# A change to a kernel

A Trainium2 kernel in Tile for eight cores. Each change is traced through the code before it is run; then its result is given, and at the end why.

## The inputs

From the reference program:

~~~python
D_MODEL = 1024
BATCH = 1
SEQ = 256
DEPTH = 2
HEAD_DIM = 64
N_HEADS = D_MODEL // HEAD_DIM
D_MIX = N_HEADS * HEAD_DIM
H_A = N_HEADS // 2
H_B = N_HEADS - H_A
H_C = N_HEADS // 2
H_D = N_HEADS - H_C
D_FF = 256 * ((8 * D_MODEL + 3 * 256 - 1) // (3 * 256))
FFN_RES_WEIGHT = 0.5
Q_BLOCK = 128
MOBA_BLOCK = 256
MOBA_TOPK = 3
MOBA_Q_BLOCK = 64
DILATED_BRANCHES = ((128, 1), (512, 4), (2048, 16))
ROPE_THETA = 10000.0
RMS_EPS = 1e-6
N_EVEN = (DEPTH + 1) // 2
N_ODD = DEPTH // 2
kernel_name = 'hybrid_sb_moba_fox_dilated_macaron'
_drawn_inputs = setup_float32
def setup_float32(seed: int = 0) -> dict:
    key = jax.random.key(0)
    ks = jax.random.split(key, 20)
    def normal(k, shape, scale):
        return jax.random.normal(k, shape, jnp.float32) * scale
    def gain(k, shape):
        return 1.0 + 0.02 * jax.random.normal(k, shape, jnp.float32)
    return {
        'x': normal(ks[0], (BATCH, SEQ, D_MODEL), 1.0),
        'norm_ffn1': gain(ks[1], (DEPTH, D_MODEL)),
        'ffn1_w_gate': normal(ks[2], (DEPTH, D_MODEL, D_FF), D_MODEL ** -0.5),
        'ffn1_w_up': normal(ks[3], (DEPTH, D_MODEL, D_FF), D_MODEL ** -0.5),
        'ffn1_w_down': normal(ks[4], (DEPTH, D_FF, D_MODEL), D_FF ** -0.5),
        'norm_mix': gain(ks[5], (DEPTH, D_MODEL)),
        'w_in_ab': normal(ks[6], (N_EVEN, D_MODEL, 3 * D_MIX), D_MODEL ** -0.5),
        'g_q_b': gain(ks[7], (N_EVEN, HEAD_DIM)),
        'g_k_b': gain(ks[8], (N_EVEN, HEAD_DIM)),
        'w_in_cd': normal(ks[9], (N_ODD, D_MODEL, 3 * D_MIX + H_C), D_MODEL ** -0.5),
        'b_f': normal(ks[10], (N_ODD, H_C), 0.1),
        'g_q_c': gain(ks[11], (N_ODD, HEAD_DIM)),
        'g_k_c': gain(ks[12], (N_ODD, HEAD_DIM)),
        'g_q_d': gain(ks[13], (N_ODD, HEAD_DIM)),
        'g_k_d': gain(ks[14], (N_ODD, HEAD_DIM)),
        'w_out': normal(ks[15], (DEPTH, D_MIX, D_MODEL), D_MIX ** -0.5),
        'norm_ffn2': gain(ks[16], (DEPTH, D_MODEL)),
        'ffn2_w_gate': normal(ks[17], (DEPTH, D_MODEL, D_FF), D_MODEL ** -0.5),
        'ffn2_w_up': normal(ks[18], (DEPTH, D_MODEL, D_FF), D_MODEL ** -0.5),
        'ffn2_w_down': normal(ks[19], (DEPTH, D_FF, D_MODEL), D_FF ** -0.5),
    }
def setup_float32(seed=0):
    import zlib
    import numpy as np
    out = dict(_drawn_inputs(seed))
    spreads = {}
    factors = {'norm_ffn1': 4.433,
     'norm_mix': 3.46,
     'g_q_b': 8.0,
     'g_k_b': 8.0,
     'b_f': 6.388,
     'g_q_c': 21.405,
     'g_k_c': 22.801,
     'g_q_d': 8.0,
     'g_k_d': 8.0,
     'norm_ffn2': 5.673}
    for name, (base, spread) in spreads.items():
        noise = np.random.default_rng([zlib.crc32(name.encode()), seed]).standard_normal(out[name].shape)
        drawn = base * np.exp(spread * noise) if base else spread * noise
        out[name] = __import__('jax').numpy.asarray(drawn.astype(out[name].dtype))
    for name, factor in factors.items():
        out[name] = (out[name] * factor).astype(out[name].dtype)
    return out
def setup_inputs():
    return {k: jnp.asarray(v).astype(jnp.bfloat16) for k, v in setup_float32(0).items()}
~~~

## The kernel

This version passes the check below. Lines that stand in the diff are not repeated here, as marked.

~~~python
import numpy as np
import ml_dtypes
import concourse.bass as bass
from concourse import mybir
ALL = ("core_a", "core_b", "hbm")
BF = mybir.dt.bfloat16
F16 = mybir.dt.float16
F32 = mybir.dt.float32
ACT = mybir.ActivationFunctionType
ALU = mybir.AluOpType
AX = mybir.AxisListType
EPS = 1e-6
NEG = -1.0e30
HSC = 1.0 / 16.0
GROUPS = [list(range(8))]
def input_shard_spec():
    return {
        "ffn1_w_gate": (None, None, ALL),
        "ffn1_w_up": (None, None, ALL),
        "ffn1_w_down": (None, None, ALL),
        "ffn2_w_gate": (None, None, ALL),
        "ffn2_w_up": (None, None, ALL),
        "ffn2_w_down": (None, None, ALL),
        "norm_mix": (None, ALL),
        "norm_ffn2": (None, ALL),
        "w_out": (None, None, ALL),
        "b_f": (None, ALL),
    }
def _tables():
    i = np.arange(128)
    ident = np.eye(128)
    tri = (i[:, None] <= i[None, :]).astype(np.float64)
    causal = np.where(i[None, :] <= i[:, None], 0.0, NEG)
    strict = np.where(i[None, :] < i[:, None], 0.0, NEG)
    def mult(d):
        m = (d <= 128).astype(int) + ((d % 4 == 0) & (d <= 512)) + ((d % 16 == 0) & (d <= 2048))
        return np.where(d >= 0, m, 0)
    d_diag = i[:, None] - i[None, :]
    lm = [np.where(mult(d) > 0, np.log(np.maximum(mult(d), 1)), NEG) for d in (128 + d_diag, d_diag)]
    hi = [m.astype(ml_dtypes.bfloat16).astype(np.float64) for m in lm]
    lo = [np.where(m < -1.0, 0.0, m - h) for m, h in zip(lm, hi)]
    b = np.concatenate([ident, tri, causal, strict, hi[0], hi[1], lo[0], lo[1]], axis=1)
    inv = 1.0 / (10000.0 ** (np.arange(0, 64, 2, dtype=np.float32) / 64))
    ang = np.arange(256, dtype=np.float32)[:, None] * inv[None, :].astype(np.float32)
    cos, sin = np.cos(ang), np.sin(ang)
    cs = np.concatenate([cos, cos, -sin, sin], axis=1).reshape(2, 128, 128).transpose(1, 0, 2)
    return b.astype(ml_dtypes.bfloat16), np.ascontiguousarray(cs.astype(np.float32))
def kernel(tc, ins, outs):
    nc = tc.nc
    btab, cstab = _tables()
    btab_d = nc.inline_tensor(btab, name="btab")
    cs_d = nc.inline_tensor(cstab, name="cstab")
    x_in, out = ins["x"][0], outs[0][0]
    with tc.sbuf_pool(name="cst", bufs=1) as cst, tc.sbuf_pool(name="wp", bufs=3) as wp, \
            tc.sbuf_pool(name="wk", bufs=2) as wk, tc.psum_pool(name="pp", bufs=1) as pp:
        def T(shape, dt, name):
# ... lines 57 to 83 stand in the diff
        ones_c = T([128, 1], BF, "ones_c")
        nc.vector.memset(ones_c[:], 1.0 / 1024.0)
        ones_f = T([128, 128], F32, "ones_f")
        nc.vector.memset(ones_f[:], 1.0)
        one_t = T([128, 1], F32, "one_t")
        nc.vector.memset(one_t[:], 1.0)
        mhalf = T([128, 4], F32, "mhalf")
        nc.vector.memset(mhalf[:], -0.5)
        zer = T([128, 256], F32, "zer")
        nc.gpsimd.memset(zer[:], 0.0)
        nge = [T([128, (h + 1) * 128 + 1], F32, f"cum{h}") for h in range(2)]
        qk5 = [T([128, 5, 64], F32, f"qk5{h}") for h in range(2)]
        for h in range(2):
            nc.gpsimd.memset(qk5[h][:, 1, :], 0.0)
# ... lines 98 to 120 stand in the diff
                    load(g[:, k:k + 2, s, 0:352], srcs[s][:, k:k + 2, :])
            dsrc = ins[f"{nm}_w_down"][l].rearrange("(r j) n -> j r n", j=352)
            dm = dsrc[0:336].rearrange("(p c) r n -> p r c n", c=3)
            dv = d[:].rearrange("p r (c n) -> p r c n", c=3)
            for k in range(0, 8, 2):
# ... lines 126 to 132 stand in the diff
            src = ins[nm][0].rearrange("(r p) c -> p r c", p=128)
            for t in range(3):
                for s in range(2):
                    col = pid * 64 + (t * 1024 + s * 512)
                    at = (2 * t + s) * 64 + (nf if t == 2 else 0)
                    load(w[:, :, at:at + 64], src[:, :, bass.ds(col, 64)])
            if nf:
                load(w[:, :, 256:257], src[:, :, bass.ds(pid + 3072, 1)])
            return w
        def load_out(l):
            w = cst.tile([128, 8, 128], BF, name=f"wo{l}")
# ... lines 144 to 169 stand in the diff
            def __getattr__(self, op):
# ... lines 171 to 177 stand in the diff
                        us = (66 + n * (2 if op == "tensor_tensor_scan" else 1)) / 960.0
                    elif self.key == "S":
# ... lines 180 to 185 stand in the diff
        class Event:
# ... lines 187 to 235 stand in the diff
        gb = T([128, 385], F32, "gb")
        CG, SG = {}, {}
        ev_own, ev_rope = [Event(), Event()], Event()
        def own_slice(h):
            ps = bank([128, 128], BF)
            P.transpose(ps, xo_r[:, h, :], ident)
            yield
            xcur[h] = T([128, 128], F32, f"x0_{h}")
            S.copy(xcur[h][:], ps)
            order.set(ev_own[h])
        def rope_tables():
            V.tensor_copy(id16[:], ident)
            V.tensor_scalar(nid16[:], ident, -1.0, None, op0=ALU.mult)
            gps = bank([128, 385], F32)
            P.matmul(gps, ones_r[:], grow[:], start=True, stop=True)
            yield
            S.copy(gb[:], gps)
            yield
            V.tensor_scalar(gb[:, 64:128], gb[:, 64:128], 8.0, None, op0=ALU.mult)
            V.tensor_scalar(gb[:, 256:384], gb[:, 256:384], 8.0, None, op0=ALU.mult)
            for l in range(2):
                g = gb[:, 0:128].rearrange("p (j d) -> p j d", j=2) if l == 0 else \
                    gb[:, 128:384].rearrange("p (j s d) -> p j s d", j=2, s=2)[:, :, 1, :]
                ga = g.rearrange("p j (a d) -> p j a d", a=2)
                for h in range(2):
                    yield
                    CG[l, h] = T([128, 2, 64], F32, f"cg{l}{h}")
                    SG[l, h] = T([128, 2, 64], F32, f"sg{l}{h}")
                    V.tensor_tensor(CG[l, h][:], g, cs[:, h, 0:64].unsqueeze(1).to_broadcast([128, 2, 64]), op=ALU.mult)
                    V.tensor_tensor(SG[l, h][:].rearrange("p j (a d) -> p j a d", a=2), ga[:, :, ::-1, :],
                                    cs[:, h, 64:128].rearrange("p (a d) -> p a d", a=2).unsqueeze(1).to_broadcast([128, 2, 2, 32]),
# ... lines 267 to 273 stand in the diff
            used = [0]
            def gather(dst, src, ev=None, pat="R p f -> S p R f"):
                sem = cc.sems[used[0]]
                used[0] += 1
                inc = cc.remote_dma_broadcast_einops(dst, src, remote_sem=sem, repeat=pat)
                cc.wait_inc(sem, inc, acquire=[dst])
                return order.set(ev or Event(), LAT)
            def power(ss, n, name):
# ... lines 282 to 318 stand in the diff
                M = 118
                tu = W([128, 2, 128], F32, "tu", 3)
                th = W([128, 128], F32, "th", 3)
                if c == 2:
                    V.tensor_tensor(tu[0:M, 0, :], gu[0:M, 0, :], rr[0:M], op=ALU.mult)
                else:
                    V.tensor_tensor(tu[0:M], gu[0:M], rr[0:M].unsqueeze(1).to_broadcast([M, 2, 128]), op=ALU.mult)
                order.set(ev_free)
                if f == 3 and (h, c) == (0, 0):
                    yield tables["back"]
                yield
                S.activation(th[0:M], tu[0:M, 0, :], ACT.Tanh, scale=0.5)
                if c == 2:
                    V.tensor_tensor(tu[0:M, 1, :], gu[0:M, 1, :], rr[0:M], op=ALU.mult)
                    if (h, f) == (1, 2):
                        order.set(tables["tanh"])
                yield
                V.scalar_tensor_tensor(th[0:M], th[0:M], 1.0, tu[0:M, 0, :], op0=ALU.add, op1=ALU.mult)
                hs = W([128, 128], F16, "hs", 6)
# ... lines 338 to 364 stand in the diff
                    for c in range(3):
                        for s in range(2):
                            for k in range(8):
# ... lines 368 to 388 stand in the diff
                for t in range(2):
                    S.activation(jk[:], p4[:, t, 1, :], ACT.Square, accum_out=sh[:, t:t + 1])
                yield
                if l == 0:
                    V.tensor_scalar(sh[:], sh[:], se[:], None, op0=ALU.add)
                    yield
                    G.tensor_tensor(rs[:], sh[:], mhalf[:, 0:2], op=ALU.pow)
                else:
                    yield tables["log"]
                    yield ev_c
                    rl = W([128, 4], F32, "rl")
                    S.activation(rl[:], sh[:], ACT.Ln, bias=se[:])
                    S.activation(rs[:], rl[:], ACT.Exp, scale=-0.5)
                order.set(ev_rs)
            def forget_gate(h, qs, rcol, ev_nl):
                fb = W([128, 1], F32, "fb")
                V.scalar_tensor_tensor(fb[:], qs[:, 256:257], rcol[:], gb[:, 384:385], op0=ALU.mult, op1=ALU.add)
                yield
                fa = W([128, 1], F32, "fa")
                S.activation(fa[:], fb[:], ACT.Abs)
                yield tables["log"]
                fe = W([128, 1], F32, "fe")
                S.activation(fe[:], fa[:], ACT.Exp, scale=-1.0)
                fl = W([128, 1], F32, "fl")
                S.activation(fl[:], fe[:], ACT.Ln, bias=one_t[:])
                fm = W([128, 1], F32, "fm")
                V.tensor_scalar(fm[:], fb[:], 0.0, None, op0=ALU.min)
                yield
                nl = T([128, 1], F32, f"nl{h}")
                V.tensor_tensor(nl[:], fl[:], fm[:], op=ALU.subtract)
                nlf[h] = nl
                order.set(ev_nl)
            def switch_table(name, after, ev):
                yield after
                nc.scalar.preload_act_table_set(name)
                order.use("S", 1.3)
                order.set(ev)
            def rotated(l, h, p5, m2, ev):
                G.tensor_tensor(m2[:].rearrange("p t (a d) -> p t a d", a=2), p5[:, :, 1, ::-1, :],
                                SG[l, h][:].rearrange("p t (a d) -> p t a d", a=2), op=ALU.mult)
                order.set(ev)
                yield
            def weights(h, l, s, z, ev_s, ops, done):
                nb = h + 1
                N = nb * 128
                zf = z.rearrange("p b k -> p (b k)")
                e = W([128, nb, 128], F16, f"pe{s}")
                ef = e[:].rearrange("p b k -> p (b k)")
                if l == 0 and s == 0:
                    th = W([128, N], F32, f"sth{h}", 1)
                    S.activation(th[:], zf, ACT.Tanh, scale=0.0625)
                    yield
                    V.tensor_scalar(th[:], th[:], -0.5, 0.5, op0=ALU.mult, op1=ALU.add)
                    cu = nge[h]
                    V.tensor_tensor_scan(cu[:, N - 1::-1], th[:, N - 1::-1], zer[:, 0:N], 1.0, op0=ALU.mult, op1=ALU.add)
                    V.scalar_tensor_tensor(ef, th[:], 1.0, cu[:, 1:N + 1], op0=ALU.subtract, op1=ALU.mult)
                    dg = nid16
                else:
                    nm = W([128, 1], F32, f"nm{s}")
                    V.reduce_max(nm[:], zf, axis=AX.X, negate=True)
                    yield
                    sm = W([128, 1], F32, f"sm{s}")
                    S.activation(ef, zf, ACT.Exp, bias=nm[:], accum_out=sm[:])
                    if (l, h, s) == (1, 1, 0):
                        order.set(tables["exp"])
                    yield
                    rc = W([128, 1], F32, f"rc{s}")
# ... lines 456 to 489 stand in the diff
                p5 = qs[:, 0:256].rearrange("p (t s a d) -> p t s a d", t=2, s=2, a=2)
                ns = 2 * l + 2
                sh, rs = W([128, ns], F32, f"sh{l}"), W([128, ns], F32, f"rs{l}")
                ev_c, ev_rs, ev_m2, ev_nl = Event(), Event(), Event(), Event()
                m1, m2 = W([128, 2, 2, 64], F32, "m1"), W([128, 2, 64], F32, "m2")
                q5 = qk5[h]
                order.start(head_scale(l, h, p4, sh, se, rs, ev_c, ev_rs))
                order.start(rotated(l, h, p5, m2, ev_m2))
                if l == 1:
                    sq2 = W([128, 2, 64], F32, "sq2")
                    V.tensor_tensor(sq2[:], p4[:, :, 0, :], p4[:, :, 0, :], op=ALU.mult)
                    V.reduce_sum(sh[:, 2:4], sq2[:], axis=AX.X)
                    order.set(ev_c)
                    order.start(forget_gate(h, qs, rcol, ev_nl))
                else:
                    V.tensor_scalar(q5[:, 0:4:3, :], p4[:, :, 0, :], rcol[:], None, op0=ALU.mult)
                V.tensor_tensor(m1[:, :, 1, :], p4[:, :, 1, :], CG[l, h][:], op=ALU.mult)
                if l == 1:
                    gcv = gb[:, 128:384].rearrange("p (t s d) -> p t s d", t=2, s=2)[:, :, 0, :]
                    V.tensor_tensor(m1[:, :, 0, :], p4[:, :, 0, :], gcv, op=ALU.mult)
                v = T([128, 128], F16, f"v{l}{h}")
                vv[l, h] = v
                V.tensor_scalar(v[:], qs[:, 256 + nf:384 + nf], rcol[:], None, op0=ALU.mult)
                yield ev_m2
                V.tensor_tensor(m1[:, :, 1, :], m1[:, :, 1, :], m2[:], op=ALU.add)
                yield ev_rs
# ... lines 516 to 522 stand in the diff
                    P.transpose(pt[:, n, :], q5f[:, at:at + 128], identf[:])
                yield
                qkT = T([128, 3, 128], F32, f"qkT{l}{h}")
                S.copy(qkT[:], pt)
                qT, kT[l, h] = (qkT[:, 2, :], qkT[:, 0, :]), qkT[:, 1, :]
                order.used.clear()
                z = [bank([128, nb, 128], F32) for _ in range(2)]
                first = [True, True]
                def mm(s, b, lhs, rhs):
                    P.matmul(z[s][:, b, :], lhs, rhs, start=first[s], stop=True, skip_group_check=True)
                    first[s] = False
                order_s = (0, 1) if l == 0 else (1, 0)
                for s in (1, 0):
                    if l == 1 and s == 1:
                        for b in range(nb):
                            m = 5 if b == h else 4
                            mm(s, b, ident, bt[:, m, :])
                            mm(s, b, ident, bt[:, m + 2, :])
# ... lines 541 to 547 stand in the diff
                    if l == 1 and s == 0:
                        yield ev_nl
                        for j in range(nb):
                            for b in range(j, nb):
                                mm(0, b, nlf[j][:].to_broadcast([128, 128]), trif[:] if b == j else ones_f[:])
# ... lines 553 to 603 stand in the diff
~~~

## The check

Each version is built for the chip and then run in the instruction-level simulator with its race detector on. The run must end, and the outputs must be finite and agree with the reference within bounds. A version can fail by a data race, a semaphore race, a deadlock, NaN or inf, wrong values, a read of memory that it has not written, or a refusal by the build. The simulator fills memory that was never written with NaN and refuses most reads of bytes that still belong to an earlier tile. Tile gives a tile its slot at its first write; tiles of one tag take their slots in the order in which the code first writes them, while other ready work may be reordered; a deadlock over slots is found when the kernel is built.

## Change 1, to the kernel above

~~~diff
--- before.py
+++ after.py
@@ -57,27 +57,28 @@
             return cst.tile(shape, dt, name=name)
         def W(shape, dt, name, bufs=2):
             return wk.tile(shape, dt, name=name, bufs=bufs)
-        xg = [[T([128, 8, 130], F16, f"xg{i}_{h}") for h in range(2)] for i in range(5)]
+        xg = [[T([128, 8, 128], F16, f"xg{i}_{h}") for h in range(2)] for i in range(5)]
+        sg = [[T([128, 8, 1], F32, f"sg{i}_{h}") for h in range(2)] for i in range(5)]
         og = [[T([128, 8, 128], F16, f"og{i}_{h}") for h in range(2)] for i in range(2)]
         hg = [[[T([128, 8, 128], F16, f"hg{i}_{h}_{c}") for c in range(3)] for h in range(2)] for i in range(4)]
         yg = [T([128, 8, 128], BF, f"yg{h}") for h in range(2)]
-        shared = [t[:] for grp in (xg, og) for pair in grp for t in pair] + [t[:] for t in yg]
+        shared = [t[:] for grp in (xg, sg, og) for pair in grp for t in pair] + [t[:] for t in yg]
         shared += [t[:] for f in hg for pair in f for t in pair]
         nc.scalar.preload_act_table_set("exp_and_others")
         bt = T([128, 8, 128], BF, "bt")
         xr = wp.tile([128, 8, 384], BF, name="wdn")[:].rearrange("p a b -> p (a b)")[:, 0:2048].rearrange("p (h c) -> p h c", h=2)
         xo_r = T([128, 2, 128], BF, "xo_r")
-        rows = T([13, 128], BF, "rows")
+        rows = T([8, 128], BF, "rows")
+        rows2 = T([5, 128], BF, "rows2")
         grow = T([1, 385], BF, "grow")
         cs = T([128, 2, 128], F32, "cs")
+        nc.scalar.dma_start(out=rows[:], in_=ins["norm_ffn1"][0].rearrange("(r c) -> r c", r=8))
         nc.sync.dma_start(out=xr[:, 0, :], in_=x_in[0:128, :])
         nc.scalar.dma_start(out=bt[:, 0, :], in_=btab_d[:, 0:128])
         nc.sync.dma_start(out=xr[:, 1, :], in_=x_in[128:256, :])
-        nc.scalar.dma_start(out=rows[0:8, :], in_=ins["norm_ffn1"][0].rearrange("(r c) -> r c", r=8))
         pid = nc.sync.partition_id()
-        nc.scalar.dma_start(out=rows[9:11, :], in_=ins["norm_mix"][:, :])
-        nc.scalar.dma_start(out=rows[11:13, :], in_=ins["norm_ffn2"][:, :])
-        nc.sync.dma_start(out=rows[8:9, :], in_=ins["norm_ffn1"][1:2, bass.ds(pid * 128, 128)])
+        nc.scalar.dma_start(out=rows2[1:3, :], in_=ins["norm_mix"][:, :])
+        nc.scalar.dma_start(out=rows2[3:5, :], in_=ins["norm_ffn2"][:, :])
         ident = bt[:, 0, :]
         ones_r = T([1, 128], BF, "ones_r")
         nc.vector.memset(ones_r[:], 1.0)
@@ -98,23 +99,25 @@
             nc.vector.memset(nge[h][:, (h + 1) * 128:(h + 1) * 128 + 1], 1.0)
         ss0 = [T([128, 1], F32, f"ss0_{h}") for h in range(2)]
         loads = []
-        free = 14
+        free = 15
         def load(out_ap, in_ap):
             ld = nc.sync.dma_start(out=out_ap, in_=in_ap)
             if len(loads) >= free:
-                depth = 3 if len(loads) < free + 8 else 2
+                depth = 2
                 tc.add_manual_dep(ld.ins, loads[-depth].ins.name,
                                   mybir.DependencyInfo(mybir.DependencyClass.Sync, mybir.DependencyReason.DATA),
                                   reason="pace weight loads")
             loads.append(ld)
         def load_ffn(nm, l):
-            g = wp.tile([128, 8, 2, 354], BF, name="wgu")
+            gf = wp.tile([128, 16 * 354 + 32], BF, name="wgu")
+            g = gf[:, 0:16 * 354].rearrange("p (k s n) -> p k s n", k=8, s=2)
             if (nm, l) == ("ffn1", 1):
                 for h in range(2):
                     nc.scalar.activation(g[:, 2 * h:2 * h + 2, :, 0:256], xr[:, h, :].rearrange("p (a b c) -> p a b c", a=2, b=2),
                                          ACT.Square, scale=1.0 / 32.0, accum_out=ss0[h][:])
             d = wp.tile([128, 8, 384], BF, name="wdn")
             nc.vector.memset(g[:, :, :, 352:354], 0.0)
+            nc.vector.memset(gf[:, 16 * 354:], 0.0)
             srcs = [ins[f"{nm}_w_{s}"][l].rearrange("(r p) c -> p r c", p=128) for s in ("gate", "up")]
             for k in range(0, 8, 2):
                 for s in range(2):
@@ -126,7 +129,7 @@
                 load(dv[0:112, k:k + 2], dm[:, k:k + 2])
             load(dv[112:117], dsrc[336:351].rearrange("(p c) r n -> p r c n", c=3))
             load(dv[117:118, :, 0], dsrc[351:352])
-            return g, d
+            return gf, d
         def load_qkv(l):
             nm, nf = ("w_in_ab", 0) if l == 0 else ("w_in_cd", 1)
             w = cst.tile([128, 8, 384 + nf], BF, name=f"wq{l}")
@@ -144,26 +147,28 @@
             for s in range(2):
                 load(w[s * 64:(s + 1) * 64], ins["w_out"][l][s * 512:(s + 1) * 512, :].rearrange("(r p) c -> p r c", p=64))
             return w
+        NB = 5
+        junk = pp.tile([128, 512], F32, name="junk", bufs=1)
         def bank(shape, dt):
             n = int(np.prod(shape[1:]))
-            t = pp.tile([128, 512 if dt == F32 else 1024], dt, name="bank", bufs=6)[0:shape[0], 0:n]
+            t = pp.tile([128, 512 if dt == F32 else 1024], dt, name="bank", bufs=NB)[0:shape[0], 0:n]
             return t.rearrange("p (a b) -> p a b", a=shape[1]) if len(shape) == 3 else t
         w_ffn = {}
         w_ffn[0] = load_ffn("ffn1", 0)
         wq, wo = {}, {}
+        nc.sync.dma_start(out=rows2[0:1, :], in_=ins["norm_ffn1"][1:2, bass.ds(pid * 128, 128)])
         nc.sync.dma_start(out=xo_r[:], in_=x_in.rearrange("(h p) c -> p h c", h=2)[:, :, bass.ds(pid * 128, 128)])
-        nc.sync.dma_start(out=cs[:], in_=cs_d[:, :, :])
+        wq[0] = load_qkv(0)
         for n, nm in enumerate(("g_q_b", "g_k_b", "g_q_c", "g_q_d", "g_k_c", "g_k_d")):
             nc.sync.dma_start(out=grow[:, n * 64:(n + 1) * 64], in_=ins[nm][:, :])
         nc.sync.dma_start(out=grow[:, 384:385], in_=ins["b_f"][:, :])
-        wq[0] = load_qkv(0)
+        load(cs[:], cs_d[:, :, :])
         load(bt[:, 1:8, :], btab_d[:, 128:1024].rearrange("p (a c) -> p a c", a=7))
         wo[0] = load_out(0)
         w_ffn[1] = load_ffn("ffn2", 0)
         w_ffn[2] = load_ffn("ffn1", 1)
         wq[1] = load_qkv(1)
         wo[1] = load_out(1)
-        w_ffn[3] = load_ffn("ffn2", 1)
         class Engine:
             def __init__(self, key, eng):
                 self.key, self.eng = key, eng
@@ -171,7 +176,7 @@
                 def call(out, *args, **kw):
                     n = int(np.prod(out.shape[1:]))
                     if self.key == "P":
-                        us = n * (0.00235 if args[0].dtype == F32 else 0.0006)
+                        us = n * (0.00205 if args[0].dtype == F32 else 0.00053)
                     elif self.key == "V":
                         if op == "reduce_max" or op == "reduce_sum":
                             n = int(np.prod(args[0].shape[1:]))
@@ -180,6 +185,8 @@
                         us = 0.12 + n / 1200.0 + (0.1 if "accum_out" in kw else 0.0)
                     else:
                         us = 0.41 if n > 4 else 0.35 + 0.16 * n
+                    if self.key == "P":
+                        order.keep_warm()
                     order.use(self.key, us)
                     return getattr(self.eng, op)(out, *args, **kw)
                 return call
@@ -187,49 +194,82 @@
             t = None
         class Order:
             def __init__(self):
-                self.free, self.live, self.now, self.used, self.count = {}, [], 0.0, set(), 0
+                self.free, self.live, self.now, self.used, self.count, self.half = {}, [], 0.0, set(), 0, 0
             def use(self, key, us):
                 self.free[key] = max(self.free.get(key, 0.0), self.now) + us
                 self.used.add(key)
+            def keep_warm(self):
+                idle = self.now - self.free.get("P", self.now)
+                if idle > 0.2:
+                    for _ in range(min(int(idle * FILL / 0.06), 60)):
+                        nc.tensor.matmul(junk[:, 0:128], ident, ident, start=True, stop=True)
+                    self.free["P"] = self.now
             def done(self):
                 return max([self.now] + [self.free[k] for k in self.used]) + (0.12 if self.used else 0.0)
-            def start(self, gen, t=None):
+            def start(self, gen, t=None, half=None):
                 self.count += 1
-                self.live.append([self.done() if t is None else t, self.count, gen, None])
+                self.live.append([self.done() if t is None else t, self.half if half is None else half, self.count, gen, None, False])
             def set(self, ev, extra=0.0):
                 ev.t = self.done() + extra
                 return ev
+            def pe(self, ev=None):
+                return ("P", ev)
             def run(self):
                 while self.live:
-                    ready = [(max(e[0], e[3].t if e[3] else 0.0), e[1], e) for e in self.live if e[3] is None or e[3].t is not None]
-                    t, _, e = min(ready, key=lambda r: r[:2])
-                    self.now, self.used = t, set()
+                    best = None
+                    for e in self.live:
+                        if e[4] is not None and e[4].t is None:
+                            continue
+                        t = max(e[0], e[4].t) if e[4] else e[0]
+                        key = (max(t, self.free.get("P", 0.0)) if e[5] else t, e[1], e[2])
+                        if best is None or key < best[0]:
+                            best = (key, t, e)
+                    _, t, e = best
+                    self.now, self.used, self.half = t, set(), e[1]
                     try:
-                        w = next(e[2])
+                        w = next(e[3])
                     except StopIteration:
                         self.live.remove(e)
                         continue
                     e[0] = self.done()
-                    e[3] = w if isinstance(w, Event) else None
+                    e[5] = isinstance(w, tuple)
+                    e[4] = w[1] if e[5] else w
         order = Order()
         P, V, S, G = Engine("P", nc.tensor), Engine("V", nc.vector), Engine("S", nc.scalar), Engine("G", nc.gpsimd)
-        LAT = 1.75
-        ps = bank([128, 13], BF)
-        nc.tensor.transpose(ps, rows[:], ident[0:13, 0:13])
-        gains = T([128, 13], F32, "gains")
-        nc.vector.tensor_copy(gains[:], ps)
+        LAT, FILL = 1.75, 0.0
+        gains, gains2 = T([128, 8], F32, "gains"), T([128, 2, 5], F32, "gains2")
         identf = T([128, 128], F32, "identf")
-        nc.vector.tensor_copy(identf[:], ident)
+        ident8 = T([128, 128], F32, "ident8")
         xt = [T([128, 8, 128], F16, f"xt{h}") for h in range(2)]
+        ev_x, ev_rr0 = [Event(), Event()], [Event(), Event()]
+        rr0 = [W([128, 128], F32, "rr") for _ in range(2)]
         xcur = [None, None]
-        for h in range(2):
+        def first_gains():
+            ps = bank([128, 8], BF)
+            P.transpose(ps, rows[:], ident[0:8, 0:8])
+            yield
+            V.tensor_copy(gains[:], ps)
+            V.tensor_copy(identf[:], ident)
+        def later_gains():
+            ps = bank([128, 5], BF)
+            P.transpose(ps, rows2[:], ident[0:5, 0:5])
+            yield
+            V.tensor_copy(gains2[:, 0, :], ps)
+            V.tensor_scalar(gains2[:, 1, :], ps, 0.5 / HSC, None, op0=ALU.mult)
+            V.tensor_scalar(ident8[:], ident, 2.0 * HSC, None, op0=ALU.mult)
+        def prepare(h):
             for q in range(2):
                 ps = bank([128, 4, 128], BF)
                 for k in range(4):
-                    nc.tensor.transpose(ps[:, k, :], xr[:, h, (q * 4 + k) * 128:(q * 4 + k + 1) * 128], ident)
-                nc.vector.tensor_tensor(xt[h][:, q * 4:q * 4 + 4, :], ps,
-                                        gains[:, q * 4:q * 4 + 4].unsqueeze(2).to_broadcast([128, 4, 128]), op=ALU.mult)
-            nc.vector.tensor_scalar(ss0[h][:], ss0[h][:], EPS, None, op0=ALU.add)
+                    P.transpose(ps[:, k, :], xr[:, h, (q * 4 + k) * 128:(q * 4 + k + 1) * 128], ident)
+                yield
+                V.tensor_tensor(xt[h][:, q * 4:q * 4 + 4, :], ps,
+                                gains[:, q * 4:q * 4 + 4].unsqueeze(2).to_broadcast([128, 4, 128]), op=ALU.mult)
+                if q == 0:
+                    V.tensor_scalar(ss0[h][:], ss0[h][:], EPS, None, op0=ALU.add)
+            order.set(ev_x[h])
+            yield
+            yield from row_rstd(ss0[h][:], rr0[h], ev_rr0[h])
         trif = T([128, 128], F32, "trif")
         id16 = T([128, 128], F16, "id16")
         nid16 = T([128, 128], F16, "nid16")
@@ -267,7 +307,7 @@
                                     op=ALU.mult)
             order.set(ev_rope)
             S.copy(trif[:], bt[:, 1, :])
-        NX = 40
+        NX = 50
         ET = mybir.EngineType
         with tc.collective(replica_groups=GROUPS, shared_outs=shared, sems=NX) as cc, \
                 tc.manual_schedule(engines={ET.PE, ET.Activation, ET.DVE, ET.Pool}):
@@ -282,37 +322,45 @@
                 r = W([128, n], F32, name)
                 G.tensor_tensor(r[:], ss, mhalf[:, 0:n], op=ALU.pow)
                 return r
-            def col_ss(xgt):
+            def col_ss(sgt):
                 ss = W([128, 1], F32, "ss")
-                parts = xgt[:].rearrange("p r c -> p (r c)").bitcast(F32).rearrange("p (r c) -> p r c", r=8)[:, :, 64]
-                V.reduce_sum(ss[:], parts, axis=AX.X)
+                V.reduce_sum(ss[:], sgt[:].rearrange("p r c -> p (r c)"), axis=AX.X)
                 return ss
             def row_rstd(ss, rr, ev):
+                if isinstance(ss, tuple):
+                    yield ss[1]
+                    ss = col_ss(ss[0])[:]
+                    yield
                 pw = power(ss, 1, "pw")
                 yield
                 diag = W([128, 128], F32, "diag")
                 V.tensor_scalar(diag[:], identf[:], pw[:], None, op0=ALU.mult)
-                yield
+                yield order.pe()
                 ps = bank([128, 128], F32)
                 P.matmul(ps, ones_f[:], diag[:], start=True, stop=True)
                 yield
                 S.copy(rr[:], ps)
                 order.set(ev)
-            def add_to_x(h, ps, c):
-                xn = W([128, 128], F32, "xcur", 4)
-                V.scalar_tensor_tensor(xn[:], ps[:], c, xcur[h][:], op0=ALU.mult, op1=ALU.add)
-                xcur[h] = xn
-            def send_x(h, i, gcol):
+            def send_x(h, i, gcol, ps, c):
+                xs = W([128, 128], F16, "xs", 4)
                 sq = W([128, 128], BF, "sq")
-                S.activation(sq[:], xcur[h][:], ACT.Square)
-                xs = W([128, 130], F16, "xs", 4)
-                V.tensor_scalar(xs[:, 0:128], xcur[h][:], gains[:, gcol:gcol + 1], None, op0=ALU.mult)
+                V.tensor_scalar(xs[:], ps, gains2[:, 0 if c == 1.0 else 1, gcol:gcol + 1], None, op0=ALU.mult)
+                ev_x, ev_s = gather(xg[i][h][:], xs[:]), Event()
+                S.activation(sq[:], ps, ACT.Square, scale=c)
+                order.start(send_ss(h, i, sq, ps, c, ev_s))
+                yield order.pe(ev_x)
+                return ev_s
+            def send_ss(h, i, sq, px, c, ev):
                 yield
                 ps = bank([128, 1], F32)
                 P.matmul(ps, sq[:], ones_c[:], start=True, stop=True)
                 yield
-                V.tensor_scalar(xs[:, 128:130].bitcast(F32), ps, EPS / 8.0, None, op0=ALU.add)
-                yield gather(xg[i][h][:].bitcast(mybir.dt.uint16), xs[:].bitcast(mybir.dt.uint16))
+                sx = W([128, 1], F32, "sx", 4)
+                V.tensor_scalar(sx[:], ps, EPS / 8.0, None, op0=ALU.add)
+                gather(sg[i][h][:], sx[:], ev)
+                xn = W([128, 128], F32, "xcur", 4)
+                V.tensor_scalar(xn[:], px, c, None, op0=ALU.mult)
+                xcur[h] = xn
             tables = {}
             def tail(h, f, c, gu, rr, ev_rr, ev_free, ev_h):
                 yield ev_rr
@@ -338,27 +386,27 @@
                 V.scalar_tensor_tensor(hs[0:M], th[0:M], 0.5 * HSC, tu[0:M, 1, :], op0=ALU.mult, op1=ALU.mult)
                 gather(hg[f][h][c][0:M], hs[0:M], ev_h)
             def ffn(h, f, xt_ap, ss, last=False, kouter=False):
-                rr, ev_rr = W([128, 128], F32, "rr"), Event()
+                rr, ev_rr = (rr0[h], ev_rr0[h]) if f == 0 else (W([128, 128], F32, "rr"), Event())
                 ev_h, ev_free = [Event() for _ in range(3)], [Event() for _ in range(3)]
                 wg, wd = w_ffn[f]
                 gus = {}
                 def mm(c, s, k, start, stop):
                     if c not in gus:
                         gus[c] = bank([128, 2, 128], F32)
-                    P.matmul(gus[c][0:118, s, :], wg[:, k, s, c:c + 352:3], xt_ap[:, k, 0:128], start=start, stop=stop)
+                    P.matmul(gus[c][:, s, :], wg[:, (2 * k + s) * 354 + c:(2 * k + s) * 354 + c + 382:3], xt_ap[:, k, 0:128], start=start, stop=stop)
                 def spawn(c):
                     order.start(tail(h, f, c, gus[c], rr, ev_rr, ev_free[c], ev_h[c]))
-                if ss is None:
-                    ss = col_ss(xt_ap)
-                    yield
-                order.start(row_rstd(ss[:], rr, ev_rr))
+                if ss is not None:
+                    order.start(row_rstd(ss, rr, ev_rr))
+                if f == 0:
+                    yield ev_x[h]
                 if kouter:
                     for k in range(8):
-                        for c in range(3):
-                            for s in range(2):
+                        for s in range(2):
+                            for c in range(3):
                                 mm(c, s, k, k == 0 and s == 0, k == 7 and s == 1)
-                        order.free["P"] = 5.5 + 0.75 * k
                         yield
+                        order.now = max(order.now, 5.7 + 1.1 * ((k + 1) // 2))
                     for c in range(3):
                         spawn(c)
                 else:
@@ -368,21 +416,21 @@
                                 mm(c, s, k, k == 0, k == 7)
                             if s == 1:
                                 spawn(c)
-                            yield
+                            yield order.pe()
                 ps = pp.tile([128, 512], F32, name="y", bufs=2)[:, 0:128]
+                if f == 0:
+                    yield ev_own[h]
+                P.matmul(ps, ident8[:], xcur[h][:], start=True, stop=False)
                 for c in range(3):
-                    yield ev_h[c]
+                    yield order.pe(ev_h[c])
                     n = 118 if c == 0 else 117
                     for r in range(8):
                         wt, ht = wd[0:n, r, c * 128:(c + 1) * 128], hg[f][h][c][0:n, r, :]
                         if last:
                             wt, ht = ht, wt
-                        P.matmul(ps, wt, ht, start=(r == 0 and c == 0), stop=(r == 7 and c == 2))
-                yield
-                if f == 0:
-                    yield ev_own[h]
-                add_to_x(h, ps, 0.5 / HSC)
-                yield
+                        P.matmul(ps, wt, ht, start=False, stop=(r == 7 and c == 2))
+                yield
+                return ps
             kT, qT, vv, nlf = {}, {}, {}, {}
             def head_scale(l, h, p4, sh, se, rs, ev_c, ev_rs):
                 jk = W([128, 64], F32, "jk")
@@ -456,34 +504,35 @@
                     V.reciprocal(rc[:], sm[:])
                     dg = W([128, 128], F16, f"dg{s}")
                     V.tensor_scalar(dg[:], id16[:], rc[:], None, op0=ALU.mult)
-                yield
+                yield order.pe()
                 pt = bank([128, nb, 128], F32)
                 for b in range(nb):
                     P.matmul(pt[:, b, :], e[:, b, :], dg[:], start=(b == 0), stop=True, skip_group_check=True)
                 yield
                 pT = W([128, nb, 128], F16, f"pT{s}")
                 (V.tensor_copy if s else S.copy)(pT[:], pt)
-                yield
+                yield order.pe()
                 for b in range(nb):
                     P.matmul(ops[s * 64:s * 64 + 64, :], vv[l, b][:, s * 64:s * 64 + 64], pT[:, b, :], start=(b == 0), stop=(b == nb - 1))
                 order.set(done)
-            def attention(h, l, xgt):
+            def column_rstd(sgt, ev_s, rcol, se, ev):
+                yield ev_s
+                ss = col_ss(sgt)
+                V.tensor_scalar(se[:], ss[:], 64.0 * EPS, None, op0=ALU.mult)
+                yield
+                G.tensor_tensor(rcol[:], ss[:], mhalf[:, 0:1], op=ALU.pow)
+                order.set(ev)
+            def attention(h, l, xgt, sgt, ev_s):
                 nf, nb = l, h + 1
-                ss = col_ss(xgt)
-                yield
-                rcol = power(ss[:], 1, "pw")
-                se = W([128, 1], F32, "se")
-                V.tensor_scalar(se[:], ss[:], 64.0 * EPS, None, op0=ALU.mult)
-                order.used.clear()
+                rcol, se, ev_rcol = W([128, 1], F32, "rcol"), W([128, 1], F32, "se"), Event()
+                order.start(column_rstd(sgt, ev_s, rcol, se, ev_rcol))
                 ps = bank([128, 384 + nf], F32)
                 for k in range(8):
                     P.matmul(ps, xgt[:, k, 0:128], wq[l][:, k, :], start=(k == 0), stop=(k == 7))
-                    if k == 3:
-                        yield
                 yield
                 qs = W([128, 385], F32, f"qs{h}", 1)
                 S.copy(qs[:, 0:384 + nf], ps)
-                yield
+                yield ev_rcol
                 if l == 0:
                     yield ev_rope
                 p4 = qs[:, 0:256].rearrange("p (t s d) -> p t s d", t=2, s=2)
@@ -516,7 +565,7 @@
                 V.tensor_tensor(q5[:, 2:5:2, :], m1[:, :, 1, :], rs[:, 0:2].unsqueeze(2).to_broadcast([128, 2, 64]), op=ALU.mult)
                 if l == 1:
                     V.tensor_tensor(q5[:, 0:4:3, :], m1[:, :, 0, :], rs[:, 2:4].unsqueeze(2).to_broadcast([128, 2, 64]), op=ALU.mult)
-                yield
+                yield order.pe()
                 pt = bank([128, 3, 128], F32)
                 q5f = q5[:].rearrange("p s d -> p (s d)")
                 for n, at in enumerate((64, 192, 0)):
@@ -541,7 +590,7 @@
                     else:
                         mm(s, h, ident, bt[:, 3 if l == 0 and s == 0 else 2, :])
                 order.used.add("S")
-                yield
+                yield order.pe()
                 ops = pp.tile([128, 512], F32, name="y", bufs=2)[:, 0:128]
                 done = [Event(), Event()]
                 for s in order_s:
@@ -553,51 +602,61 @@
                     for b in range(nb):
                         mm(s, b, qT[s], kT[l, b])
                     order.start(weights(h, l, s, z[s], None, ops, done[s]))
-                    yield
+                    yield order.pe()
                 yield done[0]
                 yield done[1]
                 os_ = T([128, 128], F16, f"os{l}{h}")
                 S.copy(os_[:], ops)
-                yield gather(og[l][h][:], os_[:])
+                yield order.pe(gather(og[l][h][:], os_[:]))
                 ps = pp.tile([128, 512], F32, name="y", bufs=2)[:, 0:128]
+                P.matmul(ps, identf[:], xcur[h][:], start=True, stop=False)
                 for r in range(8):
-                    P.matmul(ps, wo[l][:, r, :], og[l][h][:, r, :], start=(r == 0), stop=(r == 7))
-                yield
-                add_to_x(h, ps, 1.0)
-                yield
+                    P.matmul(ps, wo[l][:, r, :], og[l][h][:, r, :], start=False, stop=(r == 7))
+                yield
+                return ps
             def stream(h):
-                yield from ffn(h, 0, xt[h], ss0[h], kouter=(h == 0))
-                yield from send_x(h, 0, 9)
+                Y = 0.5 / HSC
+                ps = yield from ffn(h, 0, xt[h], None, kouter=(h == 0))
+                ev = yield from send_x(h, 0, 1, ps, Y)
                 for l in range(2):
                     if l == 1 and h == 0:
                         order.start(switch_table("natural_log_exp_and_others", tables["tanh"], tables["log"]))
-                    yield from attention(h, l, xg[3 * l][h])
+                    ps = yield from attention(h, l, xg[3 * l][h], sg[3 * l][h], ev)
                     i = 3 * l + 1
-                    yield from send_x(h, i, 11 + l)
-                    last = l == 1
-                    if last:
-                        ps = bank([128, 128], F32)
-                        P.transpose(ps, xcur[h][:], identf[:])
-                        xtok = T([128, 128], F32, f"xtok{h}")
-                        S.copy(xtok[:], ps)
-                        xcur[h] = xtok
+                    ev = yield from send_x(h, i, 3 + l, ps, 1.0)
+                    if l == 1:
                         if h == 0:
                             order.start(switch_table("exp_and_others", tables["exp"], tables["back"]))
-                        order.used.clear()
-                    yield from ffn(h, 2 * l + 1, xg[i][h], None, last=last)
-                    if not last:
-                        yield from send_x(h, 2, 8)
-                        yield from ffn(h, 2, xg[2][h], None)
-                        yield from send_x(h, 3, 10)
+                        order.start(token_major(h))
+                    ps = yield from ffn(h, 2 * l + 1, xg[i][h], (sg[i][h], ev), last=(l == 1))
+                    if l == 0:
+                        ev = yield from send_x(h, 2, 0, ps, Y)
+                        ps = yield from ffn(h, 2, xg[2][h], (sg[2][h], ev))
+                        ev = yield from send_x(h, 3, 2, ps, Y)
                 ys = T([128, 128], BF, f"ys{h}")
-                S.copy(ys[:], xcur[h][:])
+                S.mul(ys[:], ps, Y)
                 gather(yg[h][:], ys[:])
                 nc.sync.dma_start(out=out[h * 128:(h + 1) * 128, :].rearrange("p (r c) -> p r c", r=8), in_=yg[h][:])
+            def token_major(h):
+                ps = bank([128, 128], F32)
+                P.transpose(ps, xcur[h][:], identf[:])
+                yield
+                xtok = T([128, 128], F32, f"xtok{h}")
+                S.copy(xtok[:], ps)
+                xcur[h] = xtok
             for n in ("tanh", "log", "exp", "back"):
                 tables[n] = Event()
-            order.start(stream(0), 5.0)
-            order.start(stream(1), 11.0)
-            order.start(own_slice(0), 13.0)
-            order.start(own_slice(1), 15.0)
-            order.start(rope_tables(), 16.0)
+            order.start(first_gains(), 3.2, 0)
+            order.start(prepare(0), 3.4, 0)
+            order.start(prepare(1), 4.2, 1)
+            order.start(later_gains(), 8.0, 1)
+            def last_weights():
+                w_ffn[3] = load_ffn("ffn2", 1)
+                yield
+            order.start(last_weights(), 20.0, 1)
+            order.start(stream(0), 5.7, 0)
+            order.start(stream(1), 9.2, 1)
+            order.start(own_slice(0), 12.0, 0)
+            order.start(own_slice(1), 13.0, 1)
+            order.start(rope_tables(), 17.0, 1)
             order.run()
~~~

### Trace

1. The hunks in order.
- `xg` shrinks to [128,8,128] F16, and `sg` [128,8,1] F32 joins `shared`. `rows` splits into `rows` (8) and `rows2` (5).
- Load pacing changes. `wgu` becomes flat `gf` of 16*354+32 columns with one more memset.
- PSUM gets `junk` (1), `bank` goes from 6 to `NB = 5`, and `y` stays at 2. The load order changes and `w_ffn[3]` leaves the prologue.
- The Python issue model gains `half`, `pe` and `keep_warm`. The prologue transposes become generators `first_gains`, `later_gains` and `prepare`.
- `NX` goes to 50. `col_ss`, `row_rstd`, `send_x` and `send_ss` use `sg` and its own event.
- The residual is added on PE through `ident8` or `identf`. `column_rstd`, `token_major` and `last_weights` are new.

2. PSUM total: 1 + 5 + 2 = 8 tiles of 2 KiB, exactly the 8 banks per partition. With `FILL = 0.0`, `int(idle * FILL / 0.06)` is 0, so `junk` is never written or read. It fits.

3. Does the widened weight operand run out of bounds? The slice starts at (2k+s)*354+c, spans 382, step 3: ceil(382/3) = 128 columns.
- First: k=0, s=0, c=0 reads 0..381, where 354 onward belongs to the next slab.
- Middle: k=3, s=1, c=1 starts at 2479 and reaches 2860, inside slab 8.
- Last: k=7, s=1, c=2 starts at 5312, last element 5693; the tile has 5696.
- Columns 352:354 of each slab and `gf[:, 16 * 354:]` are memset, and 0:352 of each slab is loaded.
- Output rows 118..127 hold products of foreign columns, but `tail` reads `gu[0:M]` with M = 118. Every byte has a writer.

4. Accumulation bits in `kouter`. Each `gus[c]` is its own bank. At k=0, s=0 comes first with start=True and clears the bank; s=1 has start=False, finds clear bits and overwrites; later k adds. The Trainium skill's PSUM page gives this as a working idiom for groups on disjoint columns. In the other path s=1 starts only after s=0 is complete, and clearing touches bits, not data.

5. Is the residual scaled correctly? `ident8` is 2*HSC = 1/8, so ps = x/8 + sum, and Y = 0.5/HSC = 8 gives x + 8*sum, the old `add_to_x`. Attention uses `identf` with c = 1.0. The identity matmul is `start=True`, all others `start=False`, stop on the last. `last` adds a token-major `xtok` to a token-major product. For f=0 the addend waits on `ev_own[h]`. The seed goes through PE, so its bits are set and the later matmuls add.

6. Gains indices. `rows2`: row 0 is norm_ffn1[1], 1:3 norm_mix, 3:5 norm_ffn2. The calls use 1, 3+l, 0 and 2, in the matching places. `gains2[:, 1]` carries 0.5/HSC for c = Y and `gains2[:, 0]` serves c = 1.0. The square uses `scale=c`. The five-wide BF transpose pads one half-word in its own bank, and nobody reads that. The values agree.

7. Semaphores: xg 10, sg 10, og 4, hg 24, yg 2 make 50, equal to `NX`. Each gather takes a fresh index and each destination is used once, so no increment can serve another wait. `sg` is read only after `yield ev_s` or `yield ss[1]`, behind `acquire=[dst]`. That orders both the emission and the data.

8. Could a V memset of the fourth `wgu` tile stall the Vector queue? `w_ffn[3]` takes the slot of `w_ffn[0]`, whose last gate/up readers belong to stream 1. Stream 1 starts at 9.2; six chunks of 16*128*0.00053/2 = 0.54 end near 13 to 14, while `last_weights` runs at 20.0. Those PE reads are emitted earlier. The `wdn` writes are DMAs only, so they hold the sync queue, not V. The old order put the same slot wait ahead of the whole block. This closes on the modelled times.

9. The `rr`, `rcol`, `se`, `sx` and `xs` tags. `rr0` supplies f=0, and the conditional creates a new `rr` only for f>0. Two slots serve two halves, one live tile each. `rcol` and `se` have readers gated by `yield ev_rcol`. These rings hold.

10. `y`: each half holds at most one. Attention's `ops` is last read by `S.copy(os_[:], ops)` before the next `y` is written; an `ffn` result is last read by `send_ss`, well before the next `y` of that half. Two slots suffice.

11. Can five banks close a cycle? Gate/up tiles c=0..2 stay live until `rr`, and `row_rstd` itself needs a bank. With the other half's `z[0]`, `z[1]` also open that makes a sixth demand, and PE keeps the written order.
- First layer: the three `kouter` tiles last until about 10.2. Stream 1 adds c=0 at 9.2 and c=1 near 10.3; c=2 comes near 11.4, when the old tails' reads have been emitted. `rr` was already produced by `prepare`.
- Later layers: `sg` trails `xg`, so `rr` may come when three tiles are open. Whether the other half then sits between its first `z` write and its reads depends on the model times. This stays open as a possibility, with no forced cycle found.

12. Is `xcur` stale anywhere? `send_ss` rebinds it at the end, after two short yields. The stream resumes at 1.75 after the gather, and `token_major` starts there. On an idle PE, `send_ss` finishes near 1 microsecond. A backlog such as attention's 8*385*0.00053 = 1.63 could squeeze this margin, but nothing printed shows it happening. The other uses come several PE chunks later.

13. PSUM sharing: `send_x` has V and S read one bank. Both touch one tile, which the dependency tracking by bank serialises. Operands are legal: GpSimd works on SBUF only (`ss`, `mhalf`), and PE outputs are F32, or BF for BF transposes.

14. Weighing: indices, bits, semaphores and writers all close. The riskiest new access is the `row_rstd` bank with `NB = 5`, closed in the first layer by `prepare` and otherwise only possible; second is the rebinding before `token_major`. The forecast is a pass, with a deadlock as the main alternative.

Verdict before the run: it passes the check (chance of passing: 68 in 100).

### Result

The version deadlocked.

~~~text
concourse.bass_interp.DeadlockException: Deadlock detected!
Tile tu_437 (needed by I-439, InstTensorTensor from kernel.py::191) is waiting for a slot of tag 'tu' (without tag= or offset=, a tile's tag is its name) of pool 'wk' (bufs=3); all of that tag's slots are held by tu_418, tu_421, tu_424.
If the tiles on a line above must be live at the same time, raise bufs= for their tag or give some of them another tag.
Core 0, ins I-441, InstTensorScalarPtr from kernel.py::191 deadlocked waiting for instruction I-439, InstTensorTensor from kernel.py::191 to start in instruction I-441
Core 0, ins I-443, InstTensorScalarPtr from kernel.py::191 deadlocked waiting for instruction I-441, InstTensorScalarPtr from kernel.py::191 to complete in instruction I-443
Core 0, ins I-444, InstRemoteDMABroadcastHostgenTriggerAnt from kernel.py::318 deadlocked waiting for instruction I-443, InstTensorScalarPtr from kernel.py::191 to complete in instruction I-444
Core 0, ins I-445, InstRemoteWaitInc from kernel.py::319 deadlocked waiting for instruction I-444, InstRemoteDMABroadcastHostgenTriggerAnt from kernel.py::318 to complete in instruction I-445
Core 0, ins I-451, InstRemoteDMABroadcastHostgenTriggerAnt from kernel.py::318 deadlocked waiting for instruction I-450, InstTensorScalarPtr from kernel.py::191 to complete in instruction I-4
~~~

## Trying a fix

I-439 is the first write of `tu_437`; `tu_418`, `tu_421`, `tu_424` hold all three slots. The `kouter` branch spawns three tails with `rr0` ready, and their `tu` writes are emitted together. Then come one Tanh, stream 1's nine bank and matmul numbers, and I-439 from stream 1's c=0 tail. The first tail's closing reads, I-441 and I-443, come behind it on Vector. `order.start(stream(1), 9.2, 1)` with the prepared `rr` sets it off. The printed message is cut after I-450. A repair needs a slot per possible tail: three in each half, six; `th` has the same ring of three. That costs 4608 bytes per partition in a nearly full SBUF, so `qkT`, `v` and `xtok` reuse slots of tiles already dead.

~~~diff
--- before.py
+++ after.py
@@ -366,6 +366,6 @@
                 yield ev_rr
                 M = 118
-                tu = W([128, 2, 128], F32, "tu", 3)
-                th = W([128, 128], F32, "th", 3)
+                tu = W([128, 2, 128], F32, "tu", 6)
+                th = W([128, 128], F32, "th", 6)
                 if c == 2:
                     V.tensor_tensor(tu[0:M, 0, :], gu[0:M, 0, :], rr[0:M], op=ALU.mult)
@@ -557,5 +557,5 @@
                     gcv = gb[:, 128:384].rearrange("p (t s d) -> p t s d", t=2, s=2)[:, :, 0, :]
                     V.tensor_tensor(m1[:, :, 0, :], p4[:, :, 0, :], gcv, op=ALU.mult)
-                v = T([128, 128], F16, f"v{l}{h}")
+                v = W([128, 128], F16, f"v{h}", 1)
                 vv[l, h] = v
                 V.tensor_scalar(v[:], qs[:, 256 + nf:384 + nf], rcol[:], None, op0=ALU.mult)
@@ -572,5 +572,5 @@
                     P.transpose(pt[:, n, :], q5f[:, at:at + 128], identf[:])
                 yield
-                qkT = T([128, 3, 128], F32, f"qkT{l}{h}")
+                qkT = W([128, 3, 128], F32, f"qkT{h}", 1)
                 S.copy(qkT[:], pt)
                 qT, kT[l, h] = (qkT[:, 2, :], qkT[:, 0, :]), qkT[:, 1, :]
@@ -642,5 +642,5 @@
                 P.transpose(ps, xcur[h][:], identf[:])
                 yield
-                xtok = T([128, 128], F32, f"xtok{h}")
+                xtok = W([128, 128], F32, "xcur", 4)
                 S.copy(xtok[:], ps)
                 xcur[h] = xtok
~~~

A half opens no new feed-forward before its three `ev_h` are set, so six slots cover every live tail. The space total is unchanged: 4608 bytes added, 3072 + 512 + 1024 returned. The shared `qkT` and `v` slots need half 1's layer-0 reads to be emitted before half 0's layer-1 writes, and two feed-forwards lie between. The hidden risk is the five-slot `bank` ring while `rr` is late in later layers; next is the `xcur` rebinding. A pass is somewhat more likely than not. Chance of passing: 64 in 100.

The patched version passed the check.

The run confirms that the patched version builds and passes the check; it was not run on a chip. The patch cures the fault and gives up no part of the change. "A repair needs a slot per possible tail" is too strong: six covers any order, while by the printed costs the overlap that stopped this build needs four for `tu`. No run tested the `th`, `qkT`, `v` or `xtok` lines alone.

## Why change 1 failed

A tile gets its slot at its first write, and the slot is free again only after the tile's last access. Under `manual_schedule` the Vector order is the emission order, so a first write placed ahead of the reads that free its slot never starts.

By the printed costs the `kouter` tails start near 10.62 and the first one's last read is issued near 11.43; stream 1's first tail comes near 11.17. Before the change, stream 1 started at 11.0, so its first tail came near 12.5, after that release.

On a chip. The build stops while the instructions are being ordered, so no program exists and nothing reaches a chip.

The trace in hindsight. Step 9 went wrong by omission: it listed `rr`, `rcol`, `se`, `sx` and `xs` and closed with "These rings hold", but never visited `tu` or `th`. Those lines are unchanged, yet the change moved the order in which they are written.

Step 11 modelled the same overlap for banks. It put the end of the `kouter` tiles at about 10.2, though stream 1's first chunk delays the k=7 matmuls and the tails start near 10.62. Its dates for stream 1's c=1 and c=2, 10.3 and 11.4, are early as well: by the printed costs they come near 11.2 and 12.5. It also asked only when the banks' reads were emitted, which come before the last `tu` reads.

Step 14 ranked the `row_rstd` bank as the riskiest access without tracing the Vector order of the two halves. The five-bank cycle left open in step 11 stands unchanged in the patched version, and that version did not meet it; so does the `xcur` timing of step 12.

To carry over. When a change moves the start times of interleaved generators under a fixed engine order, recount every ring whose tile lives across a yield, unchanged ones included. Compare when the next writer is issued with when the earliest last access among the tiles that hold the tag's slots is issued.
